# Token mixer: PSUM bank split for the background RWKV work, earlier start of the second RWKV head group, and new pacing of its background steps

A Trainium2 kernel in Tile, reviewed for correctness before it was run.

## The reference

~~~python
import math
import jax, jax.numpy as jnp
from jax import lax
import numpy as np
D_MODEL = 2048
BATCH = 1
SEQ = 256
DEPTH = 1
ATTN_WIDTH = D_MODEL // 2
RWKV_WIDTH = D_MODEL - ATTN_WIDTH
ATTN_HEAD_DIM = 64
ATTN_HEADS = ATTN_WIDTH // (2 * ATTN_HEAD_DIM)
RWKV_HEAD_SIZE = 64
RWKV_HEADS = RWKV_WIDTH // RWKV_HEAD_SIZE
DECAY_LORA = 64
ICLR_LORA = 64
GATE_LORA = 160
D_FF = 5632
Q_BLOCK = 128
LN_EPS = 1e-5
ATTN_NORM_EPS = 1e-5
GN_EPS = 64e-5
ATTN_COLS = 3 * ATTN_WIDTH
RWKV_COLS = 3 * RWKV_WIDTH + DECAY_LORA + ICLR_LORA + GATE_LORA
IN_COLS = ATTN_COLS + RWKV_COLS
kernel_name = "hymba_diffattn_rwkv7_macaron_deepnorm"
def layer_norm(x, g, b):
    xf = x.astype(jnp.float32)
    mu = xf.mean(-1, keepdims=True)
    var = jnp.square(xf - mu).mean(-1, keepdims=True)
    return ((xf - mu) * lax.rsqrt(var + LN_EPS) * g + b).astype(x.dtype)
def swiglu(x, w_gate, w_up, w_down):
    return (jax.nn.silu(x @ w_gate) * (x @ w_up)) @ w_down
def alibi_slopes(n_heads):
    return jnp.exp2(-8.0 * (jnp.arange(n_heads, dtype=jnp.float32) + 1.0) / n_heads)
def diff_attention(q1, q2, k1, k2, v, lam):
    B, H, S, d = q1.shape
    nb = S // Q_BLOCK
    scale = d ** -0.5
    slopes = alibi_slopes(H)
    kpos = jnp.arange(S)
    def block(args):
        qa, qb, i = args
        qpos = i * Q_BLOCK + jnp.arange(Q_BLOCK)
        dist = qpos[:, None] - kpos[None, :]
        bias = jnp.where(dist[None] >= 0,
                         -slopes[:, None, None] * dist[None].astype(jnp.float32),
                         -jnp.inf)
        s1 = jnp.einsum('bhqd,bhkd->bhqk', qa, k1).astype(jnp.float32) * scale + bias
        s2 = jnp.einsum('bhqd,bhkd->bhqk', qb, k2).astype(jnp.float32) * scale + bias
        p = jax.nn.softmax(s1, axis=-1) - lam * jax.nn.softmax(s2, axis=-1)
        return jnp.einsum('bhqk,bhke->bhqe', p.astype(v.dtype), v)
    to_blocks = lambda q: q.reshape(B, H, nb, Q_BLOCK, d).transpose(2, 0, 1, 3, 4)
    o = lax.map(block, (to_blocks(q1), to_blocks(q2), jnp.arange(nb)))
    return o.transpose(1, 2, 0, 3, 4).reshape(B, H, S, 2 * d)
def diff_attn_group(pa, lq1, lk1, lq2, lk2, norm_g, lambda_init):
    B, S, _ = pa.shape
    H, d = ATTN_HEADS, ATTN_HEAD_DIM
    q = pa[..., :ATTN_WIDTH].reshape(B, S, H, 2, d).transpose(0, 2, 1, 3, 4)
    k = pa[..., ATTN_WIDTH:2 * ATTN_WIDTH].reshape(B, S, H, 2, d).transpose(0, 2, 1, 3, 4)
    v = pa[..., 2 * ATTN_WIDTH:].reshape(B, S, H, 2 * d).transpose(0, 2, 1, 3)
    lam = (jnp.exp(jnp.sum(lq1.astype(jnp.float32) * lk1.astype(jnp.float32)))
           - jnp.exp(jnp.sum(lq2.astype(jnp.float32) * lk2.astype(jnp.float32)))
           + lambda_init)
    o = diff_attention(q[..., 0, :], q[..., 1, :], k[..., 0, :], k[..., 1, :], v, lam)
    of = o.astype(jnp.float32)
    of = of * lax.rsqrt(jnp.mean(of * of, -1, keepdims=True) + ATTN_NORM_EPS) * norm_g
    of = of * (1.0 - lambda_init)
    return of.transpose(0, 2, 1, 3).reshape(B, S, ATTN_WIDTH).astype(pa.dtype)
def rwkv7_group(pr, mu, w0, w2, a0, a2, g2, k_k, k_a, r_k, gn_g, gn_b):
    B, S, _ = pr.shape
    H, N, C = RWKV_HEADS, RWKV_HEAD_SIZE, RWKV_WIDTH
    f32 = jnp.float32
    prev = jnp.pad(pr, ((0, 0), (1, 0), (0, 0)))[:, :-1]
    pr = pr + mu * (prev - pr)
    c1, c2, c3 = C, 2 * C, 3 * C
    c4, c5 = c3 + DECAY_LORA, c3 + DECAY_LORA + ICLR_LORA
    r, k, v = pr[..., :c1], pr[..., c1:c2], pr[..., c2:c3]
    wd, ad, gd = pr[..., c3:c4], pr[..., c4:c5], pr[..., c5:]
    w = -jax.nn.softplus(-(w0 + jnp.tanh(wd) @ w2)) - 0.5
    decay = jnp.exp(-jnp.exp(w.astype(f32)))
    a = jax.nn.sigmoid(a0 + ad @ a2)
    g = jax.nn.sigmoid(gd) @ g2
    kk = (k * k_k).astype(f32).reshape(B, S, H, N)
    kk = kk / jnp.maximum(jnp.linalg.norm(kk, axis=-1, keepdims=True), 1e-12)
    k = k * (1.0 + (a - 1.0) * k_a)
    heads = lambda t: t.astype(f32).reshape(B, S, H, N)
    r_h, k_h, v_h, a_h, w_h = heads(r), heads(k), heads(v), heads(a), heads(decay)
    def step(state, xs):
        r_t, w_t, k_t, v_t, kk_t, a_t = xs
        sa = jnp.einsum('bhvk,bhk->bhv', state, -kk_t)
        state = (state * w_t[:, :, None, :]
                 + sa[..., None] * (kk_t * a_t)[:, :, None, :]
                 + v_t[..., None] * k_t[:, :, None, :])
        return state, jnp.einsum('bhvk,bhk->bhv', state, r_t)
    tmaj = lambda t: t.transpose(1, 0, 2, 3)
    state0 = jnp.zeros((B, H, N, N), f32)
    _, y = lax.scan(step, state0, (tmaj(r_h), tmaj(w_h), tmaj(k_h), tmaj(v_h), tmaj(kk), tmaj(a_h)))
    y = y.transpose(1, 0, 2, 3)
    ym = y.mean(-1, keepdims=True)
    yv = jnp.square(y - ym).mean(-1, keepdims=True)
    yn = (y - ym) * lax.rsqrt(yv + GN_EPS) * gn_g.reshape(H, N) + gn_b.reshape(H, N)
    bonus = jnp.sum(r_h * k_h * r_k.astype(f32), -1, keepdims=True) * v_h
    return (yn + bonus).reshape(B, S, C).astype(pr.dtype) * g
def setup_inputs(seed: int = 0) -> dict:
    key = jax.random.key(seed)
    ks = jax.random.split(key, 40)
    f32 = jnp.float32
    L = DEPTH
    beta = (8.0 * DEPTH) ** -0.25
    nrm = lambda k, shape, s: jax.random.normal(k, shape, f32) * s
    gain = lambda k, shape: 1.0 + 0.02 * jax.random.normal(k, shape, f32)
    return {
        "x": nrm(ks[0], (BATCH, SEQ, D_MODEL), 1.0),
        "ffn1_w_gate": nrm(ks[1], (L, D_MODEL, D_FF), D_MODEL ** -0.5),
        "ffn1_w_up": nrm(ks[2], (L, D_MODEL, D_FF), D_MODEL ** -0.5),
        "ffn1_w_down": nrm(ks[3], (L, D_FF, D_MODEL), beta * D_FF ** -0.5),
        "ln1_g": gain(ks[4], (L, D_MODEL)),
        "ln1_b": nrm(ks[5], (L, D_MODEL), 0.02),
        "w_in": nrm(ks[6], (L, D_MODEL, IN_COLS), D_MODEL ** -0.5),
        "lambda_q1": nrm(ks[7], (L, ATTN_HEAD_DIM), 0.1),
        "lambda_k1": nrm(ks[8], (L, ATTN_HEAD_DIM), 0.1),
        "lambda_q2": nrm(ks[9], (L, ATTN_HEAD_DIM), 0.1),
        "lambda_k2": nrm(ks[10], (L, ATTN_HEAD_DIM), 0.1),
        "attn_norm_g": gain(ks[11], (L, 2 * ATTN_HEAD_DIM)),
        "rwkv_mu": jax.random.uniform(ks[12], (L, RWKV_COLS), f32),
        "rwkv_w0": nrm(ks[13], (L, RWKV_WIDTH), 1.0),
        "rwkv_w2": nrm(ks[14], (L, DECAY_LORA, RWKV_WIDTH), 0.3 * DECAY_LORA ** -0.5),
        "rwkv_a0": nrm(ks[15], (L, RWKV_WIDTH), 0.1),
        "rwkv_a2": nrm(ks[16], (L, ICLR_LORA, RWKV_WIDTH), 0.3 * ICLR_LORA ** -0.5),
        "rwkv_g2": nrm(ks[17], (L, GATE_LORA, RWKV_WIDTH), GATE_LORA ** -0.5),
        "rwkv_k_k": 0.85 + nrm(ks[18], (L, RWKV_WIDTH), 0.05),
        "rwkv_k_a": 1.0 + nrm(ks[19], (L, RWKV_WIDTH), 0.05),
        "rwkv_r_k": nrm(ks[20], (L, RWKV_HEADS, RWKV_HEAD_SIZE), 0.1),
        "rwkv_gn_g": gain(ks[21], (L, RWKV_WIDTH)),
        "rwkv_gn_b": nrm(ks[22], (L, RWKV_WIDTH), 0.02),
        "w_out": nrm(ks[23], (L, ATTN_WIDTH + RWKV_WIDTH, D_MODEL), beta * (ATTN_WIDTH + RWKV_WIDTH) ** -0.5),
        "ln2_g": gain(ks[24], (L, D_MODEL)),
        "ln2_b": nrm(ks[25], (L, D_MODEL), 0.02),
        "ffn2_w_gate": nrm(ks[26], (L, D_MODEL, D_FF), D_MODEL ** -0.5),
        "ffn2_w_up": nrm(ks[27], (L, D_MODEL, D_FF), D_MODEL ** -0.5),
        "ffn2_w_down": nrm(ks[28], (L, D_FF, D_MODEL), beta * D_FF ** -0.5),
        "ln3_g": gain(ks[29], (L, D_MODEL)),
        "ln3_b": nrm(ks[30], (L, D_MODEL), 0.02),
    }
def reference(x, ffn1_w_gate, ffn1_w_up, ffn1_w_down, ln1_g, ln1_b, w_in,
              lambda_q1, lambda_k1, lambda_q2, lambda_k2, attn_norm_g,
              rwkv_mu, rwkv_w0, rwkv_w2, rwkv_a0, rwkv_a2, rwkv_g2,
              rwkv_k_k, rwkv_k_a, rwkv_r_k, rwkv_gn_g, rwkv_gn_b,
              w_out, ln2_g, ln2_b, ffn2_w_gate, ffn2_w_up, ffn2_w_down, ln3_g, ln3_b):
    alpha = (2.0 * DEPTH) ** 0.25
    for l in range(DEPTH):
        lambda_init = 0.8 - 0.6 * math.exp(-0.3 * l)
        x = layer_norm(alpha * x + 0.5 * swiglu(x, ffn1_w_gate[l], ffn1_w_up[l], ffn1_w_down[l]),
                       ln1_g[l], ln1_b[l])
        p = x @ w_in[l]
        o_attn = diff_attn_group(p[..., :ATTN_COLS], lambda_q1[l], lambda_k1[l],
                                 lambda_q2[l], lambda_k2[l], attn_norm_g[l], lambda_init)
        o_rwkv = rwkv7_group(p[..., ATTN_COLS:], rwkv_mu[l], rwkv_w0[l], rwkv_w2[l],
                             rwkv_a0[l], rwkv_a2[l], rwkv_g2[l], rwkv_k_k[l], rwkv_k_a[l],
                             rwkv_r_k[l], rwkv_gn_g[l], rwkv_gn_b[l])
        mix = jnp.concatenate([o_attn, o_rwkv], axis=-1) @ w_out[l]
        x = layer_norm(alpha * x + mix, ln2_g[l], ln2_b[l])
        x = layer_norm(alpha * x + 0.5 * swiglu(x, ffn2_w_gate[l], ffn2_w_up[l], ffn2_w_down[l]),
                       ln3_g[l], ln3_b[l])
    return x
_drawn_inputs = setup_inputs
def setup_inputs(seed=0):
    import zlib
    import numpy as np
    out = dict(_drawn_inputs(seed))
    spreads = {}
    factors = {'lambda_q1': 30.504,
     'lambda_k1': 47.688,
     'lambda_q2': 25.115,
     'lambda_k2': 39.383,
     'attn_norm_g': 24.62,
     'rwkv_w2': 8.0,
     'rwkv_a0': 6.037,
     'rwkv_k_k': 63.786,
     'rwkv_k_a': 5.601,
     'rwkv_gn_g': 37.576,
     'rwkv_gn_b': 39.307,
     'ln2_g': 2.811,
     'ln2_b': 2.697,
     'ln3_g': 8.126,
     'ln3_b': 7.886}
    for name, (base, spread) in spreads.items():
        noise = np.random.default_rng([zlib.crc32(name.encode()), seed]).standard_normal(out[name].shape)
        drawn = base * np.exp(spread * noise) if base else spread * noise
        out[name] = __import__('jax').numpy.asarray(drawn.astype(out[name].dtype))
    for name, factor in factors.items():
        out[name] = (out[name] * factor).astype(out[name].dtype)
    return out
~~~

## The kernel before

This version passed the check below.

Parts that the change does not touch are left out, as marked.

~~~python
import math
from contextlib import ExitStack
import numpy as np
import concourse.bass as bass
import concourse.tile as tile
from concourse import mybir
from concourse.masks import make_identity
F32 = mybir.dt.float32
F32R = mybir.dt.float32r
AF = mybir.ActivationFunctionType
ALU = mybir.AluOpType
AX = mybir.AxisListType
P = 128
D = 2048
S = 256
DFF = 5632
NB = 512
AW = 1024
NH = 8
ALPHA = 2.0 ** 0.25
LN_EPS = 1e-5
ATTN_EPS = 1e-5
GN_EPS = 64e-5
LAMBDA_INIT = 0.8 - 0.6 * math.exp(-0.3 * 0)
LDEC = math.exp(-0.5)
SCALE = 64 ** -0.5
LAG = {"ffn": 4, "mix": 2}
NW = {"ffn": 7, "mix": 5}
NRAW = 3
BANKS = {"tr": ("at", 2), "sm": ("sm", 3), "at": ("at", 2)}
BG = 1.6
AT = 0.5
def build(tc, A, out):
    nc = tc.nc
    ctx = ExitStack()
    cp = ctx.enter_context(tc.tile_pool(name="cp", bufs=1))
    sp = ctx.enter_context(tc.tile_pool(name="sp", bufs=2))
    hp = ctx.enter_context(tc.tile_pool(name="hp", bufs=1))
    xp = ctx.enter_context(tc.tile_pool(name="xp", bufs=1))
    wp = ctx.enter_context(tc.tile_pool(name="wp", bufs=1))
    dp = ctx.enter_context(tc.tile_pool(name="dp", bufs=1, space=bass.MemoryType.DRAM))
    pa = ctx.enter_context(tc.tile_pool(name="pa", bufs=3, space=bass.MemoryType.PSUM))
    hp.tile([P, 4 * (S + 2)], F32, tag="H3", name="h3")
    HT = {"lw": "H0", "T1": "H1", "T2": "H2", "k": "H4"}
    uid = [0]
    def nm(s):
        uid[0] += 1
        return f"{s}_{uid[0]}"
    V, SC, G, T = nc.vector, nc.scalar, nc.gpsimd, nc.tensor
    ident = cp.tile([P, P], F32, tag="ident", name="ident")
    make_identity(nc, ident)
    neghalf = cp.tile([P, 1], F32, tag="neghalf", name="neghalf")
    V.memset(neghalf, -0.5)
    xs = [dp.tile([P, D], F32, tag=f"xs{t}", name=f"xs{t}") for t in range(2)]
    xT = {}
    tr_bank = []
    def transpose_split(src, tt, q, store, on_dve=False):
        tr = tr_bank[-1]()
        for j in range(4):
            T.transpose(tr[:, j, :], src[:, j * P:(j + 1) * P], ident)
        split(tr, store, tt, q, on_dve)
    def split(src, store, tt, q, on_dve=False):
        hi = xp.tile([P, 4, P], F32R, tag=f"xh{tt}{q}", name=nm("xh"))
        lo = xp.tile([P, 4, P], F32R, tag=f"xl{tt}{q}", name=nm("xl"))
        (V.tensor_copy if on_dve else SC.copy)(out=hi, in_=src)
        V.tensor_tensor(out=lo, in0=src, in1=hi.bitcast(F32), op=ALU.subtract)
        store[(tt, q)] = (hi, lo)
    def x_lhs(tt, k):
        hi, lo = xT[(tt, k // 4)]
        return hi[:, k % 4, :], lo[:, k % 4, :]
    class Stream:
        def __init__(self):
# ... lines 73 to 82 left out
        def mm(self, st, tt):
            blk, ki, n, wh, wl = st
            if ki == 0:
                self.acc[tt] = pa.tile([P, NB], F32, tag="acc", name=nm("acc"))
# ... lines 87 to 97 left out
        def block(self, src, c0, w, ks, lhs, done):
            blk = dict(ks=ks, w=w, lhs=lhs, done=done)
            for ki in range(0, len(ks), 2):
# ... lines 101 to 105 left out
                raw = wp.tile([P, n, NB], F32, tag="raw", name=nm("raw"), bufs=NRAW)
                pool = wp if self.slot < NW["mix"] else self.pool
                wh, wl = (pool.tile([P, n, NB], F32R, tag=f"{t}{self.slot}", name=nm(t)) for t in ("wh", "wl"))
# ... lines 109 to 153 left out
    KX = [(k, k) for k in range(16)]
    def ln_tail(tt, y, st, gt, bt, last):
        mv = sp.tile([P, 2], F32, tag="mv", name=nm("mv"))
        V.bn_aggr(out=mv, in_=st)
        ve = sp.tile([P, 1], F32, tag="ve", name=nm("ve"))
        V.tensor_scalar(out=ve, in0=mv[:, 1:2], scalar1=LN_EPS, scalar2=None, op0=ALU.add)
        rs = sp.tile([P, 1], F32, tag="rs", name=nm("rs"))
# ... lines 161 to 171 left out
    def load_gb(pool, g, b, tg, tb, after=None):
        gt = (hp if tg == "J1" else pool).tile([P, D], F32, tag=tg, name=nm("lng"))
        bt = pool.tile([P, D], F32, tag=tb, name=nm("lnb"))
# ... lines 175 to 180 left out
    def ffn(fp, wg, wu, wd, lg, lb, res, last, extra=None):
        y = [fp.tile([P, D], F32, tag=f"y{t}", name=nm("y")) for t in range(2)]
        st = [sp.tile([P, 4, 6], F32, tag=f"st{t}", name=nm("st"), bufs=1) for t in range(2)]
        gb = []
        j0 = 0
        for half, nj in enumerate((6, 5)):
            hT = {}
            sg = {}
            def gate_done(tt, acc):
                s = fp.tile([P, NB], F32, tag="sg", name=nm("sg"), bufs=2)
                SC.activation(out=s, in_=acc, func=AF.Silu)
                sg[tt] = s
            def up_done(tt, acc, j):
                h = fp.tile([P, NB], F32, tag="h", name=nm("h"), bufs=2)
# ... lines 195 to 198 left out
                if j < 3:
                    if tt == 0:
                        hT[j] = hp.tile([P, 4, 4, P], F32R, tag=f"J{j}", name=nm("hh"))
                    hi, lo = hT[j][:, 2 * tt], hT[j][:, 2 * tt + 1]
                else:
                    n = 3 * tt + j - 3
                    o = 8 if n == 3 else 0
                    hl = hp.tile([P, o + 8 * P], F32R, tag=f"H{n}", name=nm("hh"))
# ... lines 207 to 221 left out
            def down_done(tt, acc, n, half=half, hT=hT):
                c = slice(n * NB, (n + 1) * NB)
                if half == 0:
                    rc = fp.tile([P, NB], F32, tag="rc", name=nm("rc"), bufs=2)
# ... lines 226 to 237 left out
    def mixer_consts(fp, after):
        sc = sp.tile([P, 1], F32, tag="sc", name="sc", bufs=1)
        with tc.issue_after(G.tensor_copy(out=sc, in_=after).ins):
            return mixer_tables(fp)
    def mixer_tables(fp):
        c = {}
        vr = fp.tile([96, P], F32, tag="vr", name="vr")
# ... lines 245 to 260 left out
        vB = cp.tile([P, 96], F32, tag="vB", name="vB")
        V.tensor_copy(out=vB, in_=vt[:, 0, :96])
        om = cp.tile([P, 83], F32, tag="om", name="om")
        V.tensor_scalar(out=om, in0=vB[:, 0:83], scalar1=-1.0, scalar2=1.0, op0=ALU.mult, op1=ALU.add)
        c["om"] = om
        ge = cp.tile([P, 1], F32, tag="ge", name="ge")
        V.memset(ge, GN_EPS)
        c["ge"] = ge
        ng = cp.tile([P, 1], F32, tag="ng", name="ng")
        V.tensor_scalar(out=ng, in0=vB[:, 83:84], scalar1=1.0 - LAMBDA_INIT, scalar2=None, op0=ALU.mult)
        for k in ("maskq", "bones", "dist", "smask"):
            a = A[k]
            c[k] = cp.tile(list(a.shape), F32, tag=k, name=k)
            nc.gpsimd.dma_start(out=c[k], in_=a)
        lq = fp.tile([P, 4, 64], F32, tag="lq", name="lq")
        for i, k in enumerate(("lambda_q1", "lambda_k1", "lambda_q2", "lambda_k2")):
            nc.gpsimd.dma_start(out=lq[:, i, :], in_=A[k].to_broadcast([P, 64]))
        lp = fp.tile([P, 2, 64], F32, tag="lp", name="lp")
        V.tensor_tensor(out=lp, in0=lq[:, 0:4:2, :], in1=lq[:, 1:4:2, :], op=ALU.mult)
        ls = cp.tile([P, 2], F32, tag="ls", name="ls")
# ... lines 281 to 284 left out
    def mix(mp, pq, C):
        vB, om = C["vB"], C["om"]
        def bank(tag, shape=(P, NB)):
            return pq.tile(list(shape), F32, tag=BANKS[tag][0], name=nm(tag), bufs=BANKS[tag][1])
# ... lines 289 to 292 left out
        neglam = cp.tile([P, 1], F32, tag="neglam", name="neglam")
        le = cp.tile([P, 2], F32, tag="le", name="le")
# ... lines 295 to 297 left out
        def chan_major(acc, tt, widths, dst):
            tot = sum(widths)
            tm = mp.tile([P, NB], F32, tag="tm", name=nm("tm"), bufs=2)
# ... lines 301 to 303 left out
            for i, w in enumerate(widths):
                T.transpose(tr[:w, i, :], tm[:, o:o + w], ident)
                o += w
            dst(tr)
        def shift(praw, i, mi, dst, n=P):
            df = mp.tile([P, S], F32, tag="itmp", name=nm("df"))
            SC.activation(out=df[:n], in_=praw[:n, i, 0:S], func=AF.Copy, scale=vB[:n, mi:mi + 1])
            x1 = praw[:n, i, 1:S + 1]
            d = df[:n]
# ... lines 313 to 316 left out
        def lora_done(tt, acc):
            if tt == 0:
                pr = hp.tile([P, 4, S + 1], F32, tag="J1", name=nm("praw"))
                V.memset(pr[:, :, 0:1], 0.0)
                lora["raw"] = pr
            pr = lora["raw"]
            def dst(tr):
                c = slice(1 + tt * P, 1 + (tt + 1) * P)
                V.tensor_copy(out=pr[:, 0:2, c], in_=tr[:, 0:2, :])
                V.tensor_copy(out=pr[0:32, 2, c], in_=tr[0:32, 2, :])
            chan_major(acc, tt, [P, P, 32], dst)
            if tt == 1:
                tw = mp.tile([P, S], F32, tag="tw", name="tw")
                g1 = mp.tile([P, S], F32, tag="gs1", name="gs1")
                g2 = mp.tile([32, S], F32, tag="gs2", name="gs2")
                shift(pr, 0, 80, tw)
                shift(pr, 1, 81, g1)
                shift(pr, 2, 82, g2, 32)
                SC.activation(out=tw[0:64], in_=tw[0:64], func=AF.Tanh)
                SC.activation(out=g1, in_=g1, func=AF.Sigmoid)
                SC.activation(out=g2, in_=g2, func=AF.Sigmoid)
                lora.update(tw=tw, g1=g1, g2=g2)
        stream.block(w_in, R0 + 3072, 288, KX, x_lhs, lora_done)
        res = {}
        qq = hp.tile([P, 2, 4, S], F32, tag="J2", name="qq")
        Qt = mp.tile([P, 16 * S], F32, tag="Q", name="Q")
        Q = Qt.rearrange("p (a c e t) -> p a c e t", a=4, c=4, e=2)
        class Group:
            def __init__(self, g):
                self.AR = (hp, mp)[g].tile([P, 4, 4, 2, 64], F32, tag=("J0", "ARd")[g], name=nm("AR"))
                self.BK = mp.tile([P, 4, 4, 3, 64], F32, tag=("BKc", "BKd")[g], name=nm("BK"))
                self.vp = mp.tile([P, 4, 64 + S], F32, tag=("vv", "vvd")[g], name=nm("vv"))
                self.vv = self.vp[:, :, 64:]
                V.memset(self.vp[:, :, 0:64], 0.0)
                self.al, self.rh = self.AR[:, :, :, 0, :], self.AR[:, :, :, 1, :]
                self.be, self.ka, self.av = (self.BK[:, :, :, i, :] for i in range(3))
                self.tl = hp.tile([P, 4, S], F32, tag=HT["T2"], name=nm("tl")) if g == 0 else mp.tile([P, 4, S], F32, tag="tl", name=nm("tl"))
                self.cum = hp.tile([P, 4, S], F32, tag=HT["T1"], name=nm("cum")) if g == 0 else qq[:, 1]
        def rwkv_cols(g, prev=None):
            gr = Group(g)
            st = {"prev": prev, "group": gr}
            if prev is not None:
                prev["next"] = st
            st["gen"] = rwkv_group(g, st)
            stream.spawn(st["gen"], BG)
            def done(tt, acc, i):
                if tt == 0:
                    pr = hp.tile([P, 4, S + 1], F32, tag="J1" if g == 0 and i == 2 else "H3", name=nm("praw"))
                    V.memset(pr[:, :, 0:1], 0.0)
                    st["raw"] = pr
                pr = st["raw"]
                chan_major(acc, tt, [P] * 4, lambda tr: SC.copy(out=pr[:, :, 1 + tt * P:1 + (tt + 1) * P], in_=tr))
                if tt == 1:
                    for p in range(4):
                        d = (gr.rh[:, p], gr.ka[:, p], gr.vv[:, p, :])[i]
                        shift(pr, p, 8 * i + 4 * g + p, d)
                    st["rkv"[i]] = True
                    if i == 2:
                        st["gen2"] = rwkv_values(g, st)
                        stream.spawn(st["gen2"], BG)
            for i in (1, 0, 2):
                stream.block(w_in, R0 + i * AW + g * NB, NB, KX, x_lhs, lambda tt, acc, i=i: done(tt, acc, i))
            return st
        def col(i, g, p):
            k = 24 + 8 * i + 4 * g + p
            return vB[:, k:k + 1]
        def v4(t):
            return t.rearrange("p a (c t) -> p a c t", c=4)
        def t4(tag):
            return hp.tile([P, 4, S], F32, tag=HT[tag], name=nm(tag))
        def merge(x):
            return x.rearrange("p a c t -> p (a c) t")
        def rwkv_values(g, st):
            prev = st["prev"]
            while "rk" not in st or (prev is not None and "chain" not in prev):
                yield None
            vp, vv, rk = st["group"].vp, st["group"].vv, st["rk"]
            SV = hp.tile([P, 4, 4, 2, 64], F32, tag="J1", name=nm("SV"))
            st["SV"] = SV
            for p in range(4):
                ps = bank("sm", (P, 4, P))
                for c in range(4):
                    T.transpose(ps[:, c, :], vp[:, p, c * 64:c * 64 + P], ident)
                SC.copy(out=SV[64:128, p, :, 0, :], in_=ps[64:128, :, 0:64])
                SC.copy(out=SV[0:64, p, 0:3, 1, :], in_=ps[0:64, 1:4, 64:128])
                yield 0.3
            ps = bank("sm", (P, 4, P))
            for p in range(4):
                T.transpose(ps[0:64, p, :], vv[:, p, 192:256], ident)
            SC.copy(out=SV[0:64, :, 3, 1, :], in_=ps[0:64, :, 64:128])
            yield 0.3
            for hf in range(2):
                ps = bank("sm", (P, 2, S))
                for p in range(2):
                    T.matmul(ps[:, p, :], C["bones"], rk[:, 2 * hf + p, :], start=True, stop=True)
                V.tensor_tensor(out=vv[:, 2 * hf:2 * hf + 2, :], in0=ps, in1=vv[:, 2 * hf:2 * hf + 2, :], op=ALU.mult)
                yield 0.6
            st["values"] = True
        def rwkv_group(g, st):
            prev, gr = st["prev"], st["group"]
            AR, BK, vv, al, rh, be, ka, av, tl, cum = gr.AR, gr.BK, gr.vv, gr.al, gr.rh, gr.be, gr.ka, gr.av, gr.tl, gr.cum
            wa = cum.rearrange("p a s -> p (a s)")[:, 0:NB]
            nc.scalar.dma_start(out=wa[0:64, :], in_=A["rwkv_w2"][0, :, g * NB:(g + 1) * NB])
            nc.scalar.dma_start(out=wa[64:128, :], in_=A["rwkv_a2"][0, :, g * NB:(g + 1) * NB])
            while "tw" not in lora:
                yield None
            for hf in range(2):
                pw = bank("sm", (P, 2, S))
                pl = bank("sm", (P, 2, S))
                for i in range(2):
                    c0 = (2 * hf + i) * P
                    T.matmul(pw[:, i, :], wa[0:64, c0:c0 + P], lora["tw"][0:64], start=True, stop=True)
                    T.matmul(pl[:, i, :], wa[64:128, c0:c0 + P], lora["tw"][64:128], start=True, stop=True)
                for i in range(2):
                    p = 2 * hf + i
                    SC.activation(out=tl[:, p, :], in_=pw[:, i, :], func=AF.Sigmoid, bias=col(0, g, p))
                    SC.activation(out=av[:, p], in_=pl[:, i, :].rearrange("p (c t) -> p c t", c=4), func=AF.Sigmoid, bias=col(1, g, p))
                yield 0.6
            for p in range(4):
                V.tensor_tensor_scan(out=cum[:, p, :], data0=C["smask"], data1=tl[:, p, :], initial=0.0, op0=ALU.mult, op1=ALU.add)
            yield 1.3
            while "k" not in st:
                yield None
            for p in range(4):
                V.tensor_scalar(out=al[:, p], in0=ka[:, p], scalar1=col(2, g, p), scalar2=-1.0, op0=ALU.mult, op1=ALU.mult)
            SC.activation(out=v4(tl), in_=al, func=AF.Square)
            for p in range(4):
                V.tensor_scalar(out=be[:, p], in0=av[:, p], scalar1=-1.0, scalar2=col(3, g, p), op0=ALU.add, op1=ALU.mult)
            yield 1.0
            for hf in range(2):
                ps = bank("sm", (P, 2, S))
                for p in range(2):
                    T.matmul(ps[:, p, :], C["bones"], tl[:, 2 * hf + p, :], start=True, stop=True)
                V.tensor_scalar(out=tl[:, 2 * hf:2 * hf + 2, :], in0=ps, scalar1=1e-24, scalar2=None, op0=ALU.max)
                yield 0.6
            SC.activation(out=tl, in_=tl, func=AF.Ln)
            SC.activation(out=tl, in_=tl, func=AF.Exp, scale=-0.5)
            V.scalar_tensor_tensor(out=merge(ka), in0=merge(be), scalar=1.0, in1=merge(ka), op0=ALU.add, op1=ALU.mult)
            yield 1.1
            V.tensor_tensor(out=merge(al), in0=merge(al), in1=merge(v4(tl)), op=ALU.mult)
            yield 1.1
            SC.activation(out=tl, in_=cum, func=AF.Exp, scale=LDEC)
            SC.activation(out=cum, in_=cum, func=AF.Exp, scale=-LDEC)
            V.scalar_tensor_tensor(out=merge(av), in0=merge(av), scalar=-1.0, in1=merge(al), op0=ALU.mult, op1=ALU.mult)
            yield 1.1
            V.tensor_tensor(out=merge(ka), in0=merge(ka), in1=merge(v4(tl)), op=ALU.mult)
            yield 1.1
            V.tensor_tensor(out=merge(be[0:64]), in0=merge(av[0:64]), in1=merge(v4(tl)[0:64]), op=ALU.mult)
            V.tensor_tensor(out=merge(av[64:128]), in0=merge(av[64:128]), in1=merge(v4(tl)[64:128]), op=ALU.mult)
            yield 2.2
            PC = mp.tile([P, 4, 4], F32, tag="PC", name=nm("PC"), bufs=2)
# ... lines 468 to 471 left out
                yield None
            V.tensor_tensor(out=merge(rh), in0=merge(rh), in1=merge(v4(cum)), op=ALU.mult)
            yield 1.1
            while prev is not None and "chain" not in prev:
                yield None
            for p in range(4):
                pe = [bank("sm", (P, 4, P)) for e in range(2)]
                for c in range(4):
                    for e in range(2):
                        r = slice(64 * e, 64 * e + 64)
                        T.matmul(pe[e][:, c, :], BK[r, p, c, e:e + 2].rearrange("p a t -> p (a t)"),
                                 AR[r, p, c].rearrange("p a t -> p (a t)"), start=True, stop=True)
                for e in range(2):
                    V.tensor_tensor(out=Q[:, p, :, e, :], in0=pe[e], in1=C["maskq"][:, None, :].to_broadcast([P, 4, P]), op=ALU.mult)
                yield 1.2
            rk = t4("lw")
            for p in range(4):
                V.scalar_tensor_tensor(out=v4(rk)[:, p], in0=rh[:, p], scalar=col(4, g, p), in1=ka[:, p], op0=ALU.mult, op1=ALU.mult)
            st["rk"] = rk
            yield 1.5
            dU = dp.tile([64, 32, 32], F32, tag="dU", name=nm("dU"))
            dY = dp.tile([64, 32, 32], F32, tag="dY", name=nm("dY"))
            dYT = dp.tile([32, 32, 32], F32, tag="dYT", name=nm("dYT"))
            quad = [(d, e, slice(64 * e + 32 * d, 64 * e + 32 * d + 32), slice(32 * d, 32 * d + 32),
                     slice(32 * d + 16 * e, 32 * d + 16 * e + 16)) for d in range(2) for e in range(2)]
            for d, e, rr, cc, uu in quad:
                nc.scalar.dma_start(out=dU[uu].rearrange("u s t -> s u t"),
                                    in_=Q[rr, :, :, e, cc].rearrange("p a c t -> p (a c) t"))
            U = hp.tile([64, 32, 32], F32, tag=HT["T1"], name=nm("U"))
            nc.scalar.dma_start(out=U, in_=dU)
            Y = hp.tile([64, 32, 32], F32, tag=HT["T2"], name=nm("Y"))
# ... lines 503 to 505 left out
            for j in range(31, 0, -1):
                tmp = mp.tile([64, 256], F32, tag="Rs", name=nm("itmp"))
                tv = tmp[:, 0:j * (32 - j)].rearrange("p (a b) -> p a b", a=j)
                V.tensor_tensor(out=tv, in0=U[:, 0:j, j:j + 1].to_broadcast([64, j, 32 - j]),
                                in1=Y[:, j:j + 1, j:32].to_broadcast([64, j, 32 - j]), op=ALU.mult)
                V.tensor_tensor(out=Y[:, 0:j, j:32], in0=Y[:, 0:j, j:32], in1=tv, op=ALU.add)
                if j % 2 == 0:
                    yield 1.5
            V.tensor_copy(out=U, in_=Y.rearrange("p a b -> p b a"))
            nc.scalar.dma_start(out=dY, in_=Y)
            nc.scalar.dma_start(out=dYT, in_=U[0:32])
            while "values" not in st:
                yield None
            SV = st["SV"]
            TT = hp.tile([P, 16, 64], F32, tag=HT["lw"], name=nm("TT"))
# ... lines 521 to 523 left out
            YT = hp.tile([P, 16, 32], F32, tag=HT["T1"], name=nm("YT"))
            PT = hp.tile([P, 16, 32], F32, tag=HT["T2"], name=nm("PT"))
# ... lines 526 to 528 left out
            Qf = Q.rearrange("p a c e t -> p (a c) e t")
            ps = bank("sm", (P, 16, 32))
            for u in range(16):
                for e in range(2):
                    a, b = 64 * e, 64 * e + 32
                    T.matmul(ps[b:b + 32, u, :], Qf[a:a + 32, u, e, 32:64], YT[a:a + 32, u, :], start=True, stop=True)
            V.tensor_copy(out=PT[32:64], in_=ps[32:64])
            SC.copy(out=PT[96:128], in_=ps[96:128])
            yield 0.6
            for e in range(2):
                r = slice(64 * e, 64 * e + 64)
                SC.copy(out=Qf[r, :, e, 0:64], in_=merge(al)[r])
            ps = bank("sm", (P, 16, 32))
            for u in range(16):
                for e in range(2):
                    a, b = 64 * e, 64 * e + 32
                    T.matmul(ps[a:a + 32, u, :], PT[b:b + 32, u, :], TT[b:b + 32, u, 32:64], start=True, stop=True)
            V.tensor_copy(out=TT[0:32, :, 32:64], in_=ps[0:32])
            SC.copy(out=TT[64:96, :, 32:64], in_=ps[64:96])
            yield 0.6
            BT = [hp.tile([P, 8, 2, 64], F32, tag=HT[f"T{i + 1}"], name=nm("BT")) for i in range(2)]
            for h in range(2):
                for e in range(2):
                    r = slice(64 * e, 64 * e + 64)
                    ps = bank("sm", (P, 8, 64))
                    for i in range(8):
                        T.transpose(ps[:, i, :], BK[r, 2 * h + i // 4, i % 4, e:e + 2].rearrange("p a t -> p (a t)"), ident[r, r])
                    SC.copy(out=BT[h][:, :, e, :], in_=ps)
                yield 0.6
            st["cols"] = True
            Yc = be
            St = None
            halves = [slice(0, 64), slice(64, 128)]
            for c in range(4):
                ps = bank("sm", (P, 4, 64))
                for p in range(4):
                    for e in range(2):
                        k = halves[1 - e] if c == 0 else slice(0, P)
                        T.matmul(ps[halves[e], p, :], Q[k, p, c, e, 0:64], SV[k, p, c, e, :], start=True, stop=True)
                Rs = mp.tile([P, 4, 64], F32, tag="Rs", name=nm("Rs"))
                V.tensor_copy(out=Rs, in_=ps)
                yield 2.0
                ps = bank("sm", (P, 4, 64))
                for p in range(4):
                    for e in range(2):
                        r = halves[e]
                        T.matmul(ps[r, p, :], TT[r, 4 * p + c, :], Rs[r, p, :], start=True, stop=True)
                V.tensor_copy(out=SV[0:64, :, c, 0, :], in_=ps[0:64])
                SC.copy(out=SV[64:128, :, c, 1, :], in_=ps[64:128])
                yield 2.0
                if c < 3:
                    ps = bank("sm", (P, 4, 64))
                    for p in range(4):
                        for e in range(2):
                            T.matmul(ps[halves[e], p, :], BT[p // 2][:, 4 * (p % 2) + c, e, :], SV[:, p, c, e, :], start=True, stop=True)
                    Sn = mp.tile([P, 4, 64], F32, tag="St", name=nm("St"), bufs=2)
                    pcb = PC[:, :, c:c + 1].to_broadcast([P, 4, 64])
                    src = ps
                    if c > 0:
                        V.tensor_tensor(out=Sn, in0=ps, in1=St, op=ALU.add)
                        src = Sn
                    for e in range(2):
                        r = halves[e]
                        V.tensor_tensor(out=SV[r, :, c + 1, e, :], in0=src[r], in1=pcb[r], op=ALU.mult)
                    V.tensor_tensor(out=Sn, in0=src, in1=pcb, op=ALU.mult)
                    yield 2.0
                ps = bank("sm", (P, 4, 64))
                first = [True, True]
                for p in range(4):
                    for e in range(2):
                        r = halves[e]
                        T.matmul(ps[r, p, :], SV[:, p, c, e, :], Q[:, p, c, e, 64:128], start=first[e], stop=(c == 0), skip_group_check=True)
                        first[e] = False
                if c > 0:
                    for p in range(4):
                        for e in range(2):
                            r = halves[e]
                            T.matmul(ps[r, p, :], St[r, p, :], AR[r, p, c, 1, :], start=False, stop=True, skip_group_check=True)
                SC.copy(out=Yc[:, :, c, :], in_=ps)
                if c < 3:
                    St = Sn
                yield 2.0
            st["chain"] = True
            gt = (hp, mp)[g].tile([P, 2, NB], F32, tag=("J0", "ARd")[g], name=nm("g2"))
            g2a, g2b = gt[:, 0, :], gt[0:32, 1, :]
            nc.scalar.dma_start(out=g2a, in_=A["rwkv_g2"][0, 0:128, g * NB:(g + 1) * NB])
            nc.scalar.dma_start(out=g2b, in_=A["rwkv_g2"][0, 128:160, g * NB:(g + 1) * NB])
            for hf in range(2):
                h2 = slice(2 * hf, 2 * hf + 2)
                ps = bank("sm", (P, 2, S))
                for p in range(2):
                    T.matmul(ps[:, p, :], C["bones"], Yc[:, 2 * hf + p], start=True, stop=True)
                V.scalar_tensor_tensor(out=merge(Yc[:, h2]), in0=merge(v4(ps)), scalar=-1.0 / 64, in1=merge(Yc[:, h2]), op0=ALU.mult, op1=ALU.add)
                yield 0.6
            sq = ka
            SC.activation(out=merge(sq), in_=merge(Yc), func=AF.Square)
            nrm = sq
            for hf in range(2):
                h2 = slice(2 * hf, 2 * hf + 2)
                ps = bank("sm", (P, 2, S))
                for p in range(2):
                    T.matmul(ps[:, p, :], C["bones"], sq[:, 2 * hf + p], start=True, stop=True)
                SC.activation(out=merge(nrm[:, h2]), in_=merge(v4(ps)), func=AF.Ln, scale=1.0 / 64, bias=C["ge"])
                yield 0.6
            SC.activation(out=merge(nrm), in_=merge(nrm), func=AF.Exp, scale=-0.5)
            yield 0.6
            V.tensor_tensor(out=merge(Yc), in0=merge(Yc), in1=merge(nrm), op=ALU.mult)
            yield 0.6
            for p in range(4):
                V.tensor_scalar(out=Yc[:, p], in0=Yc[:, p], scalar1=col(5, g, p), scalar2=col(6, g, p), op0=ALU.mult, op1=ALU.add)
            yield 0.6
            V.tensor_tensor(out=sq, in0=Yc, in1=v4(vv), op=ALU.add)
            yield 0.6
            st["gate"] = True
            while g == 0 and "v" not in st.get("next", ()):
                yield None
            o = (hp, mp)[g].tile([P, 4, S], F32, tag=("H3", "vvd")[g], name=nm("og"))
            for hf in range(2):
                h2 = slice(2 * hf, 2 * hf + 2)
                ps = bank("sm", (P, 2, S))
                for p in range(2):
                    c0 = (2 * hf + p) * P
                    T.matmul(ps[:, p, :], g2a[:, c0:c0 + P], lora["g1"], start=(p == 0), stop=False, skip_group_check=True)
                for p in range(2):
                    c0 = (2 * hf + p) * P
                    T.matmul(ps[:, p, :], g2b[:, c0:c0 + P], lora["g2"], start=False, stop=True, skip_group_check=True)
                V.tensor_tensor(out=merge(v4(o[:, h2, :])), in0=merge(sq[:, h2]), in1=merge(v4(ps)), op=ALU.mult)
                yield 0.6
            res[2 + g] = o
            st["end"] = True
        def attn_cols(g):
            st = {"q": qq[:, g],
                  "k": hp.tile([P, 4, S], F32, tag=HT["k"], name=nm("k"))}
            vj = hp.tile([P, 2, NB], F32, tag="H5", name=nm("v"))
# ... lines 663 to 677 left out
        def attn_heads(g, st, heads):
            q, k, vt = st["q"], st["k"], st["v"]
            W = 3 * P
            spans = [slice(0, P), slice(P, W)]
            for h in heads:
                slope = 2.0 ** (-8.0 * (4 * g + h + 1) / NH)
                s = mp.tile([P, 2, W], F32, tag="s", name=nm("s"), bufs=2)
                mx = mp.tile([P, 2, 2], F32, tag="mx", name=nm("mx"), bufs=2)
                sm = mp.tile([P, 2, 2], F32, tag="ssum", name=nm("ssum"), bufs=2)
                rr = mp.tile([P, 2, 2], F32, tag="rr", name=nm("rr"), bufs=2)
# ... lines 688 to 699 left out
                for qb in range(2):
                    for c in range(2):
                        SC.activation(out=s[:, c, spans[qb]], in_=s[:, c, spans[qb]], func=AF.Exp, scale=SCALE,
                                      bias=mx[:, qb, c:c + 1], accum_out=sm[:, qb, c:c + 1])
                V.reciprocal(out=rr, in_=sm)
                V.tensor_scalar(out=rr[:, :, 1], in0=rr[:, :, 1], scalar1=neglam, scalar2=None, op0=ALU.mult)
                for qb in range(2):
# ... lines 707 to 709 left out
                yield 0.6
                tr = bank("at", (P, 4, P))
                for b in range(3):
                    T.transpose(tr[:, b, :], s[:, 0, b * P:(b + 1) * P], ident)
                pT = mp.tile([P, 3, P], F32, tag="pT", name=nm("pT"))
                SC.copy(out=pT, in_=tr[:, 0:3, :])
                yield 0.6
                po = bank("at", (P, 2, P))
                hc = slice(h * P, (h + 1) * P)
                T.matmul(po[:, 0, :], pT[:, 0, :], vt[0][:, hc], start=True, stop=True)
                T.matmul(po[:, 1, :], pT[:, 1, :], vt[0][:, hc], start=True, stop=False)
                T.matmul(po[:, 1, :], pT[:, 2, :], vt[1][:, hc], start=False, stop=True)
                ot = mp.tile([P, 2, P], F32, tag="ot", name=nm("ot"), bufs=2)
                ss = mp.tile([P, 2, 2], F32, tag="ss", name=nm("ss"), bufs=2)
                vr = mp.tile([P, 2, 2], F32, tag="vr", name=nm("vr"), bufs=2)
                fl = mp.tile([P, 2, 2], F32, tag="fl", name=nm("fl"), bufs=2)
                rs = mp.tile([P, 2, 2], F32, tag="ars", name=nm("ars"), bufs=2)
                for qb in range(2):
                    SC.activation(out=ot[:, qb, :], in_=po[:, qb, :], func=AF.Square, scale=2.0 ** -70, accum_out=ss[:, 1, qb:qb + 1])
                V.tensor_scalar(out=ot, in0=po, scalar1=1e18, scalar2=-1e18, op0=ALU.min, op1=ALU.max)
                for qb in range(2):
                    SC.activation(out=ot[:, qb, :], in_=ot[:, qb, :], func=AF.Square, accum_out=ss[:, 0, qb:qb + 1])
                yield 0.6
                V.tensor_scalar(out=vr[:, 0], in0=ss[:, 0], scalar1=1.0 / P, scalar2=ATTN_EPS, op0=ALU.mult, op1=ALU.add)
# ... lines 734 to 742 left out
                yield 0.6
                tr = bank("at", (P, 4, P))
                for qb in range(2):
                    T.transpose(tr[:, qb, :], ot[:, qb, :], ident)
                V.tensor_scalar(out=q[:, h, :], in0=tr[:, 0:2, :].rearrange("p a b -> p (a b)"), scalar1=C["ng"], scalar2=None, op0=ALU.mult)
                yield 0.6
            st["left"] -= 1
            if st["left"] == 0:
                res[g] = q
        def gens(*sts):
            return [g for st in sts for g in [st.get("gen"), st.get("gen2")] + st.get("gens", []) if g is not None]
        r1 = rwkv_cols(0)
        a1 = attn_cols(0)
        r2 = rwkv_cols(1, r1)
        stream.drain(gens(a1))
        a2 = attn_cols(1)
        stream.flush()
        oT = {}
        def ready(q):
            stream.drain(gens((a1, a2, r1, r2)[q]))
            for tt in range(2):
                split(res[q][:, :, tt * P:(tt + 1) * P], oT, tt, q)
        def o_lhs(tt, k):
            hi, lo = oT[(tt, k // 4)]
            return hi[:, k % 4, :], lo[:, k % 4, :]
        st = [sp.tile([P, 4, 6], F32, tag=f"st{t}", name=nm("st"), bufs=1) for t in range(2)]
        gb = []
        parts = [(0, 2), (1,), (3,)]
        rot = [0]
        def mix_bank():
            rot[0] += 1
            return bank(("sm", "at")[rot[0] % 2], (P, 4, P))
        tr_bank.append(mix_bank)
        def o_done(tt, acc, n, i):
            c = slice(n * NB, (n + 1) * NB)
            if i == 0:
                rc = mp.tile([P, NB], F32, tag="tm", name=nm("rc"), bufs=2)
                nc.scalar.dma_start(out=rc, in_=xs[tt][:, c])
                V.scalar_tensor_tensor(out=y[tt][n], in0=rc, scalar=ALPHA, in1=acc, op0=ALU.mult, op1=ALU.add)
            else:
                V.tensor_tensor(out=y[tt][n], in0=y[tt][n], in1=acc, op=ALU.add)
            if i == len(parts) - 1:
# ... lines 785 to 787 left out
        for i, qs in enumerate(parts):
            for q in qs:
                ready(q)
            if i == 0:
                yt = [hp.tile([P, 4, NB], F32, tag="J0", name=nm("y")), mp.tile([P, 4, NB], F32, tag="BKc", name=nm("y"))]
# ... lines 793 to 798 left out
    def ffn_bank(pool):
        return lambda: pool.tile([P, 4, P], F32, tag="tr", name=nm("tr"))
    with tc.tile_pool(name="fp1", bufs=1) as fp, tc.tile_pool(name="pt1", bufs=4, space=bass.MemoryType.PSUM) as pt:
        tr_bank.append(ffn_bank(pt))
        stream.phase("ffn", fp)
        xc = [fp.tile([P, D], F32, tag=f"y{tt}", name=nm("xc")) for tt in range(2)]
# ... lines 805 to 811 left out
        C = {}
# ... lines 813 to 815 left out
    with tc.tile_pool(name="mp", bufs=1) as mp, tc.tile_pool(name="pq", bufs=1, space=bass.MemoryType.PSUM) as pq:
# ... lines 817 to 819 left out
    with tc.tile_pool(name="fp2", bufs=1) as fp, tc.tile_pool(name="pt2", bufs=4, space=bass.MemoryType.PSUM) as pt:
# ... lines 821 to 825 left out
_INS = ["x", "ffn1_w_gate", "ffn1_w_up", "ffn1_w_down", "ln1_g", "ln1_b", "w_in", "lambda_q1", "lambda_k1",
# ... lines 827 to 839 left out
def kernel(**inputs):
# ... lines 841 to 846 left out
    for n, a in data.items():
        a = np.ascontiguousarray(a)
        arrays[f"in_{n}_dram"] = a
        args[n] = nc.dram_tensor(f"in_{n}_dram", a.shape, mybir.dt.from_np(a.dtype), kind="ExternalInput").ap()
    out = nc.dram_tensor("out_0_dram", (1, S, D), F32, kind="ExternalOutput").ap()
# ... lines 852 to 856 left out
~~~

## The change

The mixer runs its RWKV and attention work as background generators between the projection matmuls. The change gives the preparation stages a PSUM bank of their own (`pr`), so that they do not queue behind the scan stages, which keep two `sm` banks. It separates the start of an RWKV group from its column projections, so the second group can compute decay and learning-rate terms while the first attention projections stream. Shorter yields in the triangular inversion and in the chunk chain let the serial part advance sooner.

~~~diff
--- before.py
+++ after.py
@@ -26,9 +26,9 @@
 SCALE = 64 ** -0.5
 LAG = {"ffn": 4, "mix": 2}
 NW = {"ffn": 7, "mix": 5}
 NRAW = 3
-BANKS = {"tr": ("at", 2), "sm": ("sm", 3), "at": ("at", 2)}
+BANKS = {"tr": ("at", 2), "sm": ("sm", 2), "pr": ("pr", 1), "at": ("at", 2)}
 BG = 1.6
 AT = 0.5
 def build(tc, A, out):
     nc = tc.nc
@@ -351,15 +351,18 @@
                 self.al, self.rh = self.AR[:, :, :, 0, :], self.AR[:, :, :, 1, :]
                 self.be, self.ka, self.av = (self.BK[:, :, :, i, :] for i in range(3))
                 self.tl = hp.tile([P, 4, S], F32, tag=HT["T2"], name=nm("tl")) if g == 0 else mp.tile([P, 4, S], F32, tag="tl", name=nm("tl"))
                 self.cum = hp.tile([P, 4, S], F32, tag=HT["T1"], name=nm("cum")) if g == 0 else qq[:, 1]
-        def rwkv_cols(g, prev=None):
+        def rwkv_start(g, prev=None):
             gr = Group(g)
             st = {"prev": prev, "group": gr}
             if prev is not None:
                 prev["next"] = st
             st["gen"] = rwkv_group(g, st)
             stream.spawn(st["gen"], BG)
+            return st
+        def rwkv_cols(g, st):
+            gr = st["group"]
             def done(tt, acc, i):
                 if tt == 0:
                     pr = hp.tile([P, 4, S + 1], F32, tag="J1" if g == 0 and i == 2 else "H3", name=nm("praw"))
                     V.memset(pr[:, :, 0:1], 0.0)
@@ -375,9 +378,8 @@
                         st["gen2"] = rwkv_values(g, st)
                         stream.spawn(st["gen2"], BG)
             for i in (1, 0, 2):
                 stream.block(w_in, R0 + i * AW + g * NB, NB, KX, x_lhs, lambda tt, acc, i=i: done(tt, acc, i))
-            return st
         def col(i, g, p):
             k = 24 + 8 * i + 4 * g + p
             return vB[:, k:k + 1]
         def v4(t):
@@ -393,21 +395,21 @@
             vp, vv, rk = st["group"].vp, st["group"].vv, st["rk"]
             SV = hp.tile([P, 4, 4, 2, 64], F32, tag="J1", name=nm("SV"))
             st["SV"] = SV
             for p in range(4):
-                ps = bank("sm", (P, 4, P))
+                ps = bank("pr", (P, 4, P))
                 for c in range(4):
                     T.transpose(ps[:, c, :], vp[:, p, c * 64:c * 64 + P], ident)
                 SC.copy(out=SV[64:128, p, :, 0, :], in_=ps[64:128, :, 0:64])
                 SC.copy(out=SV[0:64, p, 0:3, 1, :], in_=ps[0:64, 1:4, 64:128])
                 yield 0.3
-            ps = bank("sm", (P, 4, P))
+            ps = bank("pr", (P, 4, P))
             for p in range(4):
                 T.transpose(ps[0:64, p, :], vv[:, p, 192:256], ident)
             SC.copy(out=SV[0:64, :, 3, 1, :], in_=ps[0:64, :, 64:128])
             yield 0.3
             for hf in range(2):
-                ps = bank("sm", (P, 2, S))
+                ps = bank("pr", (P, 2, S))
                 for p in range(2):
                     T.matmul(ps[:, p, :], C["bones"], rk[:, 2 * hf + p, :], start=True, stop=True)
                 V.tensor_tensor(out=vv[:, 2 * hf:2 * hf + 2, :], in0=ps, in1=vv[:, 2 * hf:2 * hf + 2, :], op=ALU.mult)
                 yield 0.6
@@ -420,19 +422,19 @@
             nc.scalar.dma_start(out=wa[64:128, :], in_=A["rwkv_a2"][0, :, g * NB:(g + 1) * NB])
             while "tw" not in lora:
                 yield None
             for hf in range(2):
-                pw = bank("sm", (P, 2, S))
-                pl = bank("sm", (P, 2, S))
-                for i in range(2):
-                    c0 = (2 * hf + i) * P
-                    T.matmul(pw[:, i, :], wa[0:64, c0:c0 + P], lora["tw"][0:64], start=True, stop=True)
-                    T.matmul(pl[:, i, :], wa[64:128, c0:c0 + P], lora["tw"][64:128], start=True, stop=True)
-                for i in range(2):
-                    p = 2 * hf + i
-                    SC.activation(out=tl[:, p, :], in_=pw[:, i, :], func=AF.Sigmoid, bias=col(0, g, p))
-                    SC.activation(out=av[:, p], in_=pl[:, i, :].rearrange("p (c t) -> p c t", c=4), func=AF.Sigmoid, bias=col(1, g, p))
-                yield 0.6
+                for k in range(2):
+                    ps = bank("pr", (P, 2, S))
+                    r = slice(64 * k, 64 * k + 64)
+                    for i in range(2):
+                        c0 = (2 * hf + i) * P
+                        T.matmul(ps[:, i, :], wa[r, c0:c0 + P], lora["tw"][r], start=True, stop=True)
+                    for i in range(2):
+                        p = 2 * hf + i
+                        o, x = (tl[:, p, :], ps[:, i, :]) if k == 0 else (av[:, p], ps[:, i, :].rearrange("p (c t) -> p c t", c=4))
+                        SC.activation(out=o, in_=x, func=AF.Sigmoid, bias=col(k, g, p))
+                    yield 0.6
             for p in range(4):
                 V.tensor_tensor_scan(out=cum[:, p, :], data0=C["smask"], data1=tl[:, p, :], initial=0.0, op0=ALU.mult, op1=ALU.add)
             yield 1.3
             while "k" not in st:
@@ -443,9 +445,9 @@
             for p in range(4):
                 V.tensor_scalar(out=be[:, p], in0=av[:, p], scalar1=-1.0, scalar2=col(3, g, p), op0=ALU.add, op1=ALU.mult)
             yield 1.0
             for hf in range(2):
-                ps = bank("sm", (P, 2, S))
+                ps = bank("pr", (P, 2, S))
                 for p in range(2):
                     T.matmul(ps[:, p, :], C["bones"], tl[:, 2 * hf + p, :], start=True, stop=True)
                 V.tensor_scalar(out=tl[:, 2 * hf:2 * hf + 2, :], in0=ps, scalar1=1e-24, scalar2=None, op0=ALU.max)
                 yield 0.6
@@ -474,9 +476,9 @@
             yield 1.1
             while prev is not None and "chain" not in prev:
                 yield None
             for p in range(4):
-                pe = [bank("sm", (P, 4, P)) for e in range(2)]
+                pe = [bank("sm", (P, 4, P)), bank(("sm", "pr")[p % 2], (P, 4, P))]
                 for c in range(4):
                     for e in range(2):
                         r = slice(64 * e, 64 * e + 64)
                         T.matmul(pe[e][:, c, :], BK[r, p, c, e:e + 2].rearrange("p a t -> p (a t)"),
@@ -509,9 +511,9 @@
                 V.tensor_tensor(out=tv, in0=U[:, 0:j, j:j + 1].to_broadcast([64, j, 32 - j]),
                                 in1=Y[:, j:j + 1, j:32].to_broadcast([64, j, 32 - j]), op=ALU.mult)
                 V.tensor_tensor(out=Y[:, 0:j, j:32], in0=Y[:, 0:j, j:32], in1=tv, op=ALU.add)
                 if j % 2 == 0:
-                    yield 1.5
+                    yield 1.0
             V.tensor_copy(out=U, in_=Y.rearrange("p a b -> p b a"))
             nc.scalar.dma_start(out=dY, in_=Y)
             nc.scalar.dma_start(out=dYT, in_=U[0:32])
             while "values" not in st:
@@ -566,17 +568,17 @@
                         k = halves[1 - e] if c == 0 else slice(0, P)
                         T.matmul(ps[halves[e], p, :], Q[k, p, c, e, 0:64], SV[k, p, c, e, :], start=True, stop=True)
                 Rs = mp.tile([P, 4, 64], F32, tag="Rs", name=nm("Rs"))
                 V.tensor_copy(out=Rs, in_=ps)
-                yield 2.0
+                yield 0.6
                 ps = bank("sm", (P, 4, 64))
                 for p in range(4):
                     for e in range(2):
                         r = halves[e]
                         T.matmul(ps[r, p, :], TT[r, 4 * p + c, :], Rs[r, p, :], start=True, stop=True)
                 V.tensor_copy(out=SV[0:64, :, c, 0, :], in_=ps[0:64])
                 SC.copy(out=SV[64:128, :, c, 1, :], in_=ps[64:128])
-                yield 2.0
+                yield 0.6
                 if c < 3:
                     ps = bank("sm", (P, 4, 64))
                     for p in range(4):
                         for e in range(2):
@@ -590,9 +592,9 @@
                     for e in range(2):
                         r = halves[e]
                         V.tensor_tensor(out=SV[r, :, c + 1, e, :], in0=src[r], in1=pcb[r], op=ALU.mult)
                     V.tensor_tensor(out=Sn, in0=src, in1=pcb, op=ALU.mult)
-                    yield 2.0
+                    yield 0.6
                 ps = bank("sm", (P, 4, 64))
                 first = [True, True]
                 for p in range(4):
                     for e in range(2):
@@ -606,9 +608,9 @@
                             T.matmul(ps[r, p, :], St[r, p, :], AR[r, p, c, 1, :], start=False, stop=True, skip_group_check=True)
                 SC.copy(out=Yc[:, :, c, :], in_=ps)
                 if c < 3:
                     St = Sn
-                yield 2.0
+                yield 0.6
             st["chain"] = True
             gt = (hp, mp)[g].tile([P, 2, NB], F32, tag=("J0", "ARd")[g], name=nm("g2"))
             g2a, g2b = gt[:, 0, :], gt[0:32, 1, :]
             nc.scalar.dma_start(out=g2a, in_=A["rwkv_g2"][0, 0:128, g * NB:(g + 1) * NB])
@@ -750,11 +752,13 @@
             if st["left"] == 0:
                 res[g] = q
         def gens(*sts):
             return [g for st in sts for g in [st.get("gen"), st.get("gen2")] + st.get("gens", []) if g is not None]
-        r1 = rwkv_cols(0)
+        r1 = rwkv_start(0)
+        rwkv_cols(0, r1)
+        r2 = rwkv_start(1, r1)
         a1 = attn_cols(0)
-        r2 = rwkv_cols(1, r1)
+        rwkv_cols(1, r2)
         stream.drain(gens(a1))
         a2 = attn_cols(1)
         stream.flush()
         oT = {}
~~~

## The check

The check is the build for the chip, then a run in the instruction-level simulator with its race detector on. The run must end, and the outputs must be finite and agree with the reference within bounds. The ways it can end:

A. it passes
B. a data race: two accesses to the same memory (SBUF, PSUM or DRAM) that nothing orders, a PSUM bank conflict among them
C. a semaphore race: a wait that different increments can meet, or an increment or clear that is not ordered with a wait and can change what the wait sees
D. deadlock or hang: instructions wait on each other for ever, whether the build finds the cycle, the simulator stops, or the run times out
E. NaN or inf turns up in an output or on the way
F. wrong values: finite, but they differ from the reference by more than the check allows
G. a read of memory that was never written or still holds another tile's data, or an access out of bounds
H. the build refuses the kernel: no space, an operand or instruction that the hardware rules do not allow, or a check of the builder such as low-precision accumulation
I. the chip stops the program with an error

## The review, before the run

**PSUM capacity.** Before, the mixer held 3 `acc` + 3 `sm` + 2 `at` = 8 banks. Now it holds 3 + 2 `sm` + 1 `pr` + 2 `at` = 8. Every `bank("pr", ...)` shape is `(P, 4, P)` or `(P, 2, S)`, which is 512 fp32 or 2 KiB, exactly one bank. The Trainium skill's PSUM page gives eight such banks per partition, so the budget is full but not exceeded.

**One-slot `pr` and two-slot `sm`: deadlock.** A stuck slot needs a tile that is still to be used by, or after, the instruction that first writes its tag's next tile in code order. In all visible uses the tile is taken, filled and drained between two yields.
- Decay/learning-rate loop: `ps = bank("pr", (P, 2, S))`, two matmuls, two Sigmoids, then `yield 0.6`. The old `pw`/`pl` pair is now sequential, so one slot is enough.
- Norm loop and `rwkv_values`: each `ps` is read by V or SC before the yield.
- Score loop: even `p` takes two `sm`, odd `p` takes one `sm` and one `pr`. Never more than two `sm` are live, and `pe[0]` and `pe[1]` are always different banks, so the two row halves write separate banks.
- Chunk chain: each `ps` is copied or combined before its yield. `src = ps` at `c == 0` is also finished within the step.
- `mix_bank` alternates `sm` and `at`, and `split` consumes the tile at once.

Program order is therefore a valid slot order whichever way the generators interleave.

**Rewritten projection loop.** `r = slice(64 * k, 64 * k + 64)` selects `wa[r]` and `lora["tw"][r]`: rows 0:64 for `rwkv_w2`, 64:128 for `rwkv_a2`, as before. `col(k, g, p)` gives bias 0 for `tl` and 1 for `av`. The rearranged view matches `av[:, p]` as `[P, 4, 64]`. Each matmul has `start=True, stop=True` on its own columns. By the skill's PSUM page a start clears bits and leaves data, so the first half survives the second start.

**Earlier second group.** `Group(1)` uses `ARd`, `BKd`, `vvd`, its own `tl` in `mp`, and `qq[:, 1]`. Group 0 uses `J0`, `BKc`, `vv`, `H1`, `H2`. Before its `"k" not in st` wait, group 1 touches only its own tiles, `lora["tw"]`, constants and `pr`. Attention group 0 uses `qq[:, 0]`.

**Buffers shared by the two groups.** `Q`, `H0`, `H1`, `H2`, `Rs` and the DRAM scratch are reached by group 1 only after `while prev is not None and "chain" not in prev`. `SV` in `J1` has the same condition in `rwkv_values`. `chain` is set after the last reads of `Q`, `SV`, `TT` and `AR`. `PC` has two slots for two groups. `St` has two slots, and `Sn` at `c == 2` reuses the one last read at `c == 1`.

**`H3`.** Group 0's output tile waits for `"v"` in `next`. `prev["next"] = st` is now set earlier, but `"v"` is still set only after the third `praw` has been shifted. If `next` is missing, the default `()` keeps it waiting.

**Least trusted place: `qq[:, 1]`.** It is group 1's `cum` until `merge(rh) * v4(cum)`, and then the query tile of `attn_cols(1)`. If the query columns were traced first, the values would be wrong with no race. Part of the stream and of `attn_cols` is not shown. The change moves the risk the safe way: projection and scan are issued before `k` arrives, and a whole value block still separates `r` from `attn_cols(1)`. That order already held in the passing version.

**Python plumbing.** `rwkv_cols` gets `gr` from `st["group"]`; `r1` and `r2` come from `rwkv_start`, and `gen2` is still stored in `st`. After `stream.flush()`, `r2["v"]` exists, so draining `r1` ends, and then `r2` sees `chain`.

**Numerics.** Same operations on the same operands; only issue order and bank choice differ. No new uninitialised read: each `pr` region read was written in the same step.

Chances: A 90, B 1, C 1, D 3, E 0.5, F 2.5, G 1, H 1, I 0.
Forecast: A

## The result

The version passed the check. It also gave the right result on a Trainium2 chip.

## An earlier try

An earlier version of this change failed with a data race:

~~~text
PsumBankConflict: PSUM bank conflict (core 0): PE WRITE(pr_1052_5681) and the earlier PE WRITE(pr_1052_5681) both use PSUM bank 5, partitions 0-31, and nothing orders them: the earlier instruction is PE instruction #3450 and engine PE is only synchronized with PE instructions through #3431. PSUM collision: two Tensor Engine matmuls from different row tiles (stationary operands at SBUF partitions 0 and 64, tiling mode 64x128) write the same PSUM bank quadrant (partitions 0-127 and 0-127) without ordering. The PE array runs different row tiles of one tiling mode concurrently; on trn2 this is NRT error 1004 (PSUM_COLLISION) at 4 or more fp32 columns per matmul and silently wrong sums at 1-2 columns. Order the two with a semaphore wait, or put them on different banks. (neuron-cc's scheduler fences such pairs, in a pass concourse does not run; Tile serializes the accesses to each PSUM bank.)
[cut]
~~~

From that version to this one:

~~~diff
--- before.py
+++ after.py
@@ -416,26 +416,30 @@
             st["values"] = True
         def rwkv_group(g, st):
             prev, gr = st["prev"], st["group"]
             AR, BK, vv, al, rh, be, ka, av, tl, cum = gr.AR, gr.BK, gr.vv, gr.al, gr.rh, gr.be, gr.ka, gr.av, gr.tl, gr.cum
             wa = cum.rearrange("p a s -> p (a s)")[:, 0:NB]
             nc.scalar.dma_start(out=wa[0:64, :], in_=A["rwkv_w2"][0, :, g * NB:(g + 1) * NB])
             nc.scalar.dma_start(out=wa[64:128, :], in_=A["rwkv_a2"][0, :, g * NB:(g + 1) * NB])
             while "tw" not in lora:
                 yield None
-            for p in range(4):
-                ps = bank("pr", (P, 2, S))
-                c0 = p * P
-                T.matmul(ps[:, 0, :], wa[0:64, c0:c0 + P], lora["tw"][0:64], start=True, stop=True)
-                T.matmul(ps[:, 1, :], wa[64:128, c0:c0 + P], lora["tw"][64:128], start=True, stop=True)
-                SC.activation(out=tl[:, p, :], in_=ps[:, 0, :], func=AF.Sigmoid, bias=col(0, g, p))
-                SC.activation(out=av[:, p], in_=ps[:, 1, :].rearrange("p (c t) -> p c t", c=4), func=AF.Sigmoid, bias=col(1, g, p))
-                yield 0.6
+            for hf in range(2):
+                for k in range(2):
+                    ps = bank("pr", (P, 2, S))
+                    r = slice(64 * k, 64 * k + 64)
+                    for i in range(2):
+                        c0 = (2 * hf + i) * P
+                        T.matmul(ps[:, i, :], wa[r, c0:c0 + P], lora["tw"][r], start=True, stop=True)
+                    for i in range(2):
+                        p = 2 * hf + i
+                        o, x = (tl[:, p, :], ps[:, i, :]) if k == 0 else (av[:, p], ps[:, i, :].rearrange("p (c t) -> p c t", c=4))
+                        SC.activation(out=o, in_=x, func=AF.Sigmoid, bias=col(k, g, p))
+                    yield 0.6
             for p in range(4):
                 V.tensor_tensor_scan(out=cum[:, p, :], data0=C["smask"], data1=tl[:, p, :], initial=0.0, op0=ALU.mult, op1=ALU.add)
             yield 1.3
             while "k" not in st:
                 yield None
             for p in range(4):
                 V.tensor_scalar(out=al[:, p], in0=ka[:, p], scalar1=col(2, g, p), scalar2=-1.0, op0=ALU.mult, op1=ALU.mult)
             SC.activation(out=v4(tl), in_=al, func=AF.Square)
             for p in range(4):
~~~

## Which parts matter

Each of these was run through the same check:

- the change without its part at lines 403 to 434 (from `ps = bank("sm", (P, 4, P))`) of the kernel before: passed the check

## Why

**Row halves in one bank.** This was the tightest place, and the earlier try decides it. There one `pr` tile took `T.matmul(ps[:, 0, :], wa[0:64, c0:c0 + P], ...)` and `T.matmul(ps[:, 1, :], wa[64:128, c0:c0 + P], ...)`. Each writes all 128 partitions of its own 256 columns, so no byte is shared, and Tile put no wait between them.

The stationary operands start at SBUF partitions 0 and 64, so the two run in different row tiles of the PE array. The race detector stopped on "two Tensor Engine matmuls from different row tiles (stationary operands at SBUF partitions 0 and 64, tiling mode 64x128)". The PSUM page of the Trainium skill says the same of the chip: such writes into one bank and quadrant collide, even from one engine.

The version here puts `ps = bank("pr", (P, 2, S))` inside `for k in range(2)`, with `r = slice(64 * k, 64 * k + 64)`. Both matmuls of one tile now use the same row half.

The next `k` takes the only `pr` slot again with the other half. Its first matmul must wait for the slot, and the slot is free only after both `SC.activation(out=o, in_=x, ...)` have read it. Those reads wait for the earlier matmuls. The change of row tile is therefore ordered through the Scalar engine.

**The run with a part left out.** Lines 403 to 434 of the kernel before hold the second and third bank requests of `rwkv_values` and this projection loop. With those as before, the version passed. There `pw` receives only rows 0:64 and `pl` only rows 64:128, in two live `sm` tiles. So the `k` loop is not the only safe form, and two `sm` slots are enough for that pair. The unsafe form is both halves in one bank with nothing to order them.

**Score loop.** `pe = [bank("sm", (P, 4, P)), bank(("sm", "pr")[p % 2], (P, 4, P))]` keeps the halves apart: `pe[0]` takes rows 0:64 and `pe[1]` rows 64:128. For even `p` both are `sm` tiles live together, which fills the two slots. For odd `p` they have different tags. `V.tensor_tensor(out=Q[:, p, :, e, :], in0=pe[e], ...)` reads each before the next `p` asks for a bank. A single `pr` tile for both halves, with nothing to order them, would repeat the pattern of the earlier try; that form was not run.

**Slots.** The mixer's PSUM holds 3 `acc`, 2 `sm`, 1 `pr` and 2 `at`, which is 8 banks. In the lines shown, no `sm` or `pr` tile outlives the step between two yields that fills it. A waiter on `pr` therefore stands in code order after the last reader of the previous `pr` tile, however the generators interleave. Holding a `pr` tile over a yield, while another generator takes one and the holder reads its own later, would break this.

**Group 1 started early.** `rwkv_start(1, r1)` builds `ARd`, `BKd`, `vvd`, its own `tl`, and `cum` as `qq[:, 1]`. Attention group 0 uses `qq[:, 0]`. In the lines shown of `rwkv_group`, group 1 takes `Q`, `Rs` and the tags `H0`, `H1` and `H2` after `while prev is not None and "chain" not in prev`; `PC`, requested earlier, has two slots. `wa` lies inside `cum`, and `V.tensor_tensor_scan(out=cum[:, p, :], ...)` follows the last matmul that reads `wa`.

**Not settled.** That group 1 finishes with `qq[:, 1]` before `attn_cols(1)` fills it depends on the pacing by the stream, part of which is left out above. The pass shows that the order holds for these yields, not by what margin. Which of the new yields or bank moves helps speed is not shown.

## On a chip

A pass in the simulator need not show every overlap the chip might produce; this version also gave the right result on a Trainium2 chip. The earlier try is not shown on a chip; its two matmuls write 256 columns each, and the Trainium skill's PSUM page reports error 1004 for different row tiles in one bank and quadrant at 4 or more columns.

## The review in hindsight

The forecast was right. The slot argument was sound: "In all visible uses the tile is taken, filled and drained between two yields." For the lines shown, that answers the question of a deadlock over one `pr` slot and two `sm` slots.

There is one real flaw. For the rewritten projection loop the review said "The old `pw`/`pl` pair is now sequential, so one slot is enough", and then checked operand slices, biases and `start` bits. It counted slots but did not ask there which rows of the PE array feed each bank. Those checks would have let the earlier try through as well: its columns are disjoint, its slices and biases are right, and each tile is drained before the yield. The score loop did get the question, in "the two row halves write separate banks". The same question at `wa[r, c0:c0 + P]` shows that `r` is fixed for a whole tile; the wait for the one slot then orders the two halves. The 1 for B was right, but no line in the review tied it to row tiles at that place.

The weight put on `qq[:, 1]` was reasonable. "That order already held in the passing version" was inferred from a pass, with part of the stream left out.

## What to carry to other kernels

When matmuls are repacked into fewer PSUM banks, list for each bank the start partition of every stationary operand. Two matmuls from different row tiles of one tiling mode must not write the same bank and quadrant unless something orders them, even when their columns are disjoint and both run on the Tensor engine. Give each row half its own bank, or let an evacuation that frees a single slot stand between the halves. For a one-slot tag shared by several generators, a tile that is filled and fully read before its generator yields, and before it writes another tile of that tag, keeps program order a valid slot order for that tag.
